# A change to a kernel

A Trainium2 kernel in Tile. Each change is traced through the code before it is run; then its result is given, and at the end why.

## The inputs

From the reference program:

~~~python
D_MODEL = 1024
BATCH = 1
SEQ = 256
DEPTH = 4
GRID_W = 64
CTX_LEN = 256
N_MIXERS = 3
N_A = (DEPTH + 2) // 3
N_B = (DEPTH + 1) // 3
N_C = DEPTH // 3
N_MOD = 6
SSD_EXPAND = 2
D_INNER = SSD_EXPAND * D_MODEL
SSD_HEADDIM = 64
SSD_HEADS = D_INNER // SSD_HEADDIM
SSD_GROUPS = 4
SSD_HPG = SSD_HEADS // SSD_GROUPS
SSD_STATE = 128
SSD_CONV_W = 5
SSD_CHUNK = 128
SSD_CONV_DIM = D_INNER + 2 * SSD_GROUPS * SSD_STATE
SSD_IN_DIM = D_INNER + SSD_CONV_DIM + 2 * SSD_HEADS
ATTN_HEAD_DIM = 64
ATTN_Q_HEADS = D_MODEL // ATTN_HEAD_DIM
ATTN_KV_HEADS = 4
ATTN_GROUP = ATTN_Q_HEADS // ATTN_KV_HEADS
ATTN_WINDOW = 128
ATTN_BLOCK = 128
ATTN_BAND = ATTN_BLOCK + 2 * ATTN_WINDOW
ATTN_QKV_DIM = (ATTN_Q_HEADS + 2 * ATTN_KV_HEADS) * ATTN_HEAD_DIM
ROPE_BASE = 10000.0
ROPE_FREQS = ATTN_HEAD_DIM // 4
GMLP_WIDTH = 2 * D_MODEL
GMLP_GROUPS = 8
GMLP_GROUP_DIM = GMLP_WIDTH // GMLP_GROUPS
GMLP_CHUNK = 128
FFN_HIDDEN = -(-8 * D_MODEL // (3 * 256)) * 256
~~~

The reference program's inputs, by name, type and shape:

~~~text
x: float32 [1, 256, 1024]
c: float32 [1, 1024]
ctx: float32 [1, 256, 1024]
c_ctx: float32 [1024]
w_mod: float32 [4, 1024, 6144]
b_mod: float32 [4, 6144]
norm_g: float32 [4, 2, 1024]
final_g: float32 [1024]
ssd_w_in: float32 [2, 1024, 5184]
ssd_conv_w: float32 [2, 5, 3072]
ssd_conv_b: float32 [2, 3072]
ssd_a_log: float32 [2, 2, 32]
ssd_dt_bias: float32 [2, 2, 32]
ssd_d: float32 [2, 32]
ssd_norm_w: float32 [2, 2048]
ssd_w_out: float32 [2, 2048, 1024]
attn_w_qkv: float32 [1, 1024, 1536]
attn_sink: float32 [1, 16]
attn_w_o: float32 [1, 1024, 1024]
gmlp_w_in: float32 [1, 1024, 4096]
gmlp_ln_g: float32 [1, 2048]
gmlp_ln_b: float32 [1, 2048]
gmlp_w_s: float32 [1, 8, 128, 128]
gmlp_b_s: float32 [1, 8, 128]
gmlp_w_out: float32 [1, 2048, 1024]
ffn_w_in: float32 [4, 1024, 5632]
ffn_w_out: float32 [4, 2816, 1024]
~~~

## The kernel

This version passes the check below. Parts that the changes do not touch are left out, as marked.

~~~python
from contextlib import ExitStack
import numpy as np
import concourse.bass as bass
import concourse.tile as tile
from concourse import mybir
from concourse._compat import with_exitstack
F32 = mybir.dt.float32
F32R = mybir.dt.float32r
BF16 = mybir.dt.bfloat16
I32 = mybir.dt.int32
AF = mybir.ActivationFunctionType
ALU = mybir.AluOpType
AX = mybir.AxisListType
PSUM = bass.MemoryType.PSUM
P = 128
D = 1024
KD = D // P
T = 512
HT = 256
DEPTH = 4
DI = 2048
NH = 32
FH = 2816
NF = FH // P
FPARTS = (8, 7, 7)
CTX, LAT = 0, 1
NEG = -3.0e38
LOG1P_TERMS = 8
DT_LEAST = 1.0e-37
RAW_BUFS = 3
PIECE = 512
NORM_LEAD = 1000
POOL_ROWS = 1
SG_BUFS = 2
SS_BUFS = {"E": 2, "W": 4, "xw": 3, "yt": 3, "st": 5, "bt": 2, "ct": 3, "xt": 3, "bm": 1, "cu": 1, "cl": 1}
SS_TURN = (
# ... lines 37 to 39 left out
SS_OUT = ((0, 0), (0, 1), (1, 0), (1, 1)) + tuple((hv, m) for m in range(2, 8) for hv in range(2))
EARLY = 2
MOD_RATE = 3
OUT_POOL = 1
MOD_EARLY = 2
GQP = (0, 1)
XWA = tuple((d, c) for d in range(2) for c in range(4))
XWP = ((), ((1, 3),))
XGP = (0, 0)
WEP = ((), ())
LOP = (1, 1)
SHARE = ((0, 5), (0, 6), (0, 7))
SHARE_LO = 1
YT_MM = 0
YP_LATE = 0
YT_COPY = 1
SLOTS = ((2,) * 9 + (1,) * 4 + (2, 1, 1), (4, 4, 4, 4, 2, 2, 2, 2))
TSP = ((), ())
QF_BUFS = 7
P4_BUFS = 4
SOFT_AHEAD = 3
SC_MM = (3,)
SC_FROM = 4
SPLIT_BUFS = 4
TAIL_POOL = (5, 7)
C_BMOD = 0
C_NG = C_BMOD + DEPTH * 48
C_FG = C_NG + DEPTH * 16
C_CW = C_FG + 8
C_CB = C_CW + 2 * 5 * 24
C_NW = C_CB + 2 * 24
C_LG = C_NW + 2 * 16
C_LB = C_LG + 16
C_CV = C_LB + 16
C_DTB = C_CV + 16
NPAR = C_DTB + 2
PAD = 16
K_ID, K_ONE = 0, 128
NK0 = 256
K_LE, K_GE, K_GT, K_LT = 256, 384, 512, 640
# ... lines 80 to 82 left out
K_SG, K_CM = 1664, 2304
NKALL = 2560
def half(h):
    return slice(h * HT, (h + 1) * HT)
class Builder:
    def __init__(self, ctx, tc, ap):
        self.ctx, self.tc, self.nc, self.ap = ctx, tc, tc.nc, ap
        nc = self.nc
        pool = lambda name, bufs=1, **kw: ctx.enter_context(tc.tile_pool(name=name, bufs=bufs, **kw))
        self.cp = pool("cp")
        self.sp = pool("sp", 2)
        self.wp = pool("wp")
# ... lines 95 to 99 left out
        self.par = cp.tile([P, NPAR + PAD], F32, name="par")[:, :NPAR]
        nc.sync.dma_start(self.par, ap["pars"])
        self.k0 = cp.tile([P, NK0], F32, name="k0")
# ... lines 103 to 105 left out
        self.h = [cp.tile([P, KD, HT], F32, name=f"h{i}") for i in range(2)]
# ... lines 107 to 110 left out
        self.a_hi = self.a_lo = None
        self.acc, self.sqlast = {}, None
        self.plan = []
        self.ready = {}
        self.emitted = 0
        self.ahead = 2
        self.lo_eng = nc.vector
        self.lo_alt = None
    def chunk(self, src, n, narrow=False):
        self.plan.append((src, n, bool(narrow)))
        return len(self.plan) - 1
    def load(self, src, n):
        raw = self.wp.tile([P, 1024], F32, tag="raw", name="raw", bufs=RAW_BUFS)
        self.nc.sync.dma_start(raw[:, :n], src)
        return raw
    def pump(self, upto):
        nc = self.nc
        while self.emitted < min(upto + 1, len(self.plan)):
# ... lines 129 to 132 left out
            hi, lo = (
                self.wp.tile([P, 1088], F32R, tag=f"{nm}{i}", name=f"{nm}{i}", bufs=1)[:, s : s + 1024]
# ... lines 135 to 143 left out
    def get(self, idx):
        self.pump(idx + self.ahead)
        return self.ready.pop(idx)
    def mm3(self, out, wh, wl, xh, xl, first, last):
        nc = self.nc
        nc.tensor.matmul(out, wh, xh, start=first, stop=False)
        nc.tensor.matmul(out, wh, xl, start=False, stop=False)
        self.last_mm = nc.tensor.matmul(out, wl, xh, start=False, stop=last).ins
# ... lines 152 to 170 left out
    def product(self, w, ks, rhs, mcols, t0, t1, epi):
        hi, lo = w
        acc = self.pm.tile([P, 512], F32, tag="mm", name="mm")
        o = acc[:mcols, : t1 - t0]
        for j, k in enumerate(ks):
            xh, xl = rhs(k, slice(t0, t1))
            sl = slice(j * mcols, (j + 1) * mcols)
            self.mm3(o, hi[:, sl], lo[:, sl], xh, xl, j == 0, j == len(ks) - 1)
        epi(t0, t1, o)
    def rhs_a(self, k, sl):
        return self.a_hi[:, k, sl], self.a_lo[:, k, sl]
    def split(self, hi, lo, src, scale=None):
        nc = self.nc
        if scale is None:
            nc.scalar.copy(hi, src)
            nc.vector.tensor_tensor(out=lo, in0=src, in1=hi.bitcast(F32), op=ALU.subtract)
        else:
            nc.scalar.activation(hi, src, AF.Identity, scale=scale)
            nc.vector.scalar_tensor_tensor(lo, src, scale, hi.bitcast(F32), ALU.mult, ALU.subtract)
    def rsqrt(self, v, n, mul, add, root=None):
        nc, sp = self.nc, self.sp
        x = sp.tile([P, 8], F32, tag="rq_x", name="rq_x")[:, :n]
        nc.vector.tensor_scalar(x, v, mul, add, ALU.mult, ALU.add)
        y = sp.tile([P, 8], F32, tag="rq_y", name="rq_y")[:, :n]
        t = sp.tile([P, 8], F32, tag="rq_t", name="rq_t")[:, :n]
# ... lines 196 to 198 left out
        else:
            nc.vector.tensor_scalar(t.bitcast(I32), x.bitcast(I32), 1, None, ALU.arith_shift_right)
            nc.vector.tensor_scalar(y.bitcast(I32), t.bitcast(I32), -1.0, float(0x5F3759DF), ALU.mult, ALU.add)
        for _ in range(3 if root is None else 1):
            nc.vector.tensor_tensor(out=t, in0=y, in1=y, op=ALU.mult)
            nc.vector.scalar_tensor_tensor(t, t, -0.5, x, ALU.mult, ALU.mult)
            nc.vector.scalar_tensor_tensor(y, t, 1.5, y, ALU.add, ALU.mult)
        return y
    def to_row(self, out, r, n):
        for i in range(n):
            self.nc.tensor.matmul(
                out[:, i * P : (i + 1) * P], r[:, i : i + 1].to_broadcast([P, P]), self.ident, start=True, stop=True
            )
    def sq(self, hf, m, first, adder=None, apart=False):
        nc = self.nc
        src = self.h[hf][:, m, :]
        if first:
            self.acc[hf] = self.sp.tile([P, HT], F32, tag=f"sqacc{hf}", name="sqacc", bufs=1)
            nc.scalar.activation(self.acc[hf], src, AF.Square)
        else:
            t = self.sp.tile([P, HT], F32, tag="sqt", name="sqt", bufs=2)
            nc.scalar.activation(t, src, AF.Square)
            if apart:
                self.sqlast = t
                return
            eng = adder or (nc.vector if m >= KD - 2 else nc.gpsimd)
            eng.tensor_tensor(out=self.acc[hf], in0=self.acc[hf], in1=t, op=ALU.add)
    def resid(self, m, hf, src, g, last, apart=False):
        h = self.h[hf][:, m, :]
        self.nc.vector.scalar_tensor_tensor(h, src, g[:, hf, m : m + 1], h, ALU.mult, ALU.add)
        if last:
            self.sq(hf, m, m == 0, apart=apart)
    def rms(self, *hfs, root=None):
        nc = self.nc
        st = self.ps.tile([P, 512], F32, tag="s", name="st")
        n = 2 * len(hfs)
        for i in range(n):
            parts = [self.acc[hfs[i // 2]]] + ([self.sqlast] if self.sqlast is not None else [])
            for t in parts:
                nc.tensor.matmul(
                    st[:, i : i + 1], t[:, (i % 2) * P : (i % 2 + 1) * P], self.ones[:, 0:1],
                    start=t is parts[0], stop=t is parts[-1],
                )
        return self.rsqrt(st[:, 0:n], n, 1.0 / D, 1e-6, root)
    def rms_row(self, *hfs, root=None):
        r = self.rms(*hfs, root=root)
        row = self.ps.tile([P, 512], F32, tag="s", name="row")
        self.to_row(row, r, 2 * len(hfs))
        return row
    def new_a(self):
        self.a_hi = self.ap_.tile([P, KD, T], F32R, tag="a_hi", name="a_hi")
        self.a_lo = self.ap_.tile([P, KD, T], F32R, tag="a_lo", name="a_lo")
    def norm(self, hf, A, S):
        with self.tc.high_priority(NORM_LEAD):
            self.norm_(hf, A, S)
    def norm_(self, hf, A, S):
        self.norm_tiles(hf, A, S, self.rms_row(hf)[:, :HT], range(KD))
    def norm_tiles(self, hf, A, S, row, ks):
        nc = self.nc
        for k in ks:
            a, b = A[:, hf, k : k + 1], S[:, hf, k : k + 1]
            t = self.sp.tile([P, HT], F32, tag="nt", name="nt", bufs=2)
            nc.vector.scalar_tensor_tensor(t, self.h[hf][:, k, :], a, row, ALU.mult, ALU.mult)
            hi = self.a_hi[:, k, half(hf)]
            nc.scalar.activation(hi, t, AF.Identity, bias=b)
            nc.vector.scalar_tensor_tensor(self.a_lo[:, k, half(hf)], t, b, hi.bitcast(F32), ALU.add, ALU.subtract)
    def norm_shared(self, hf, A, S, rows, k):
        nc = self.nc
        t = self.sp.tile([P, HT], F32, tag="sqt", name="ns", bufs=2)
        nc.gpsimd.tensor_tensor(out=t, in0=self.h[hf][:, k, :], in1=rows, op=ALU.mult)
        nc.scalar.activation(t, t, AF.Identity, bias=S[:, hf, k : k + 1], scale=A[:, hf, k : k + 1])
        hi, lo = self.a_hi[:, k, half(hf)], self.a_lo[:, k, half(hf)]
        nc.scalar.copy(hi, t)
        (nc.gpsimd if SHARE_LO else nc.vector).tensor_tensor(out=lo, in0=t, in1=hi.bitcast(F32), op=ALU.subtract)
    def raw_start(self, mod):
        self.new_a()
        for i in range(2):
            self.split(self.a_hi[:, :, HT + i], self.a_lo[:, :, HT + i], mod[:, 3, LAT, :])
    def raw_tile(self, m, mod):
        self.split(self.a_hi[:, m, :HT], self.a_lo[:, m, :HT], self.h[LAT][:, m, :], mod[:, 4, LAT, m : m + 1])
    def mod_finish(self, layer, seg, ks=slice(0, 8)):
        nc = self.nc
        m = self.mod[layer][:, seg, :, ks]
        n = ks.stop - ks.start
        c0 = C_BMOD + layer * 48 + seg * 8
        b = self.par[:, c0 + ks.start : c0 + ks.stop]
        nc.vector.tensor_tensor(out=m, in0=m, in1=b.unsqueeze(1).to_broadcast([P, 2, n]), op=ALU.add)
        if seg in (1, 4):
            c0 = C_NG + (layer * 2 + (seg == 4)) * 8
            g = self.par[:, c0 + ks.start : c0 + ks.stop]
            nc.vector.scalar_tensor_tensor(m, m, 1.0, g.unsqueeze(1).to_broadcast([P, 2, n]), ALU.add, ALU.mult)
    def mod_alloc(self, layer):
        self.mod[layer] = self.cp.tile([P, 6, 2, 8], F32, tag="mod", name="mod", bufs=2)
    def mod_first(self, layer, pool):
        nc, m = self.nc, self.mod[layer]
        src = self.ap["w_mod0"][:, : 2 * D].rearrange("k (s c) -> k s c", s=2)
        for hb in range(2):
            acc = self.ps.tile([P, 512], F32, tag="s", name="macc")
            for j in range(KD):
                if j % 2 == 0:
                    w2 = pool.tile([P, 4, 512], F32, tag="xg", name="mw", bufs=4)
                w = w2[:, 2 * (j % 2) : 2 * (j % 2) + 2, :]
                nc.sync.dma_start(w, src[j * P : (j + 1) * P, :, hb * 512 : (hb + 1) * 512])
                for q in range(4):
                    mm = nc.tensor.matmul(
                        acc[32 * q : 32 * q + 32, :256], self.cm[:, j, :], w[:, q // 2, (q % 2) * 256 : (q % 2 + 1) * 256],
                        start=(j == 0), stop=(j == KD - 1), tile_position=(0, 32 * q),
                    )
                if j < KD - 1:
                    yield mm.ins
            rows = self.sp.tile([P, HT], F32, tag="nt", name="rows", bufs=2)
            nc.vector.tensor_copy(rows, acc[:, :256])
            tp = self.pt.tile([P, 2, P], F32, tag="t", name="mtp")
            for i in range(2):
# ... lines 313 to 323 left out
    def mod_steps(self, layer, segs):
        nc = self.nc
        acc = self.ps.tile([P, 512], F32, tag="s", name="macc")
        for j in range(KD):
            for s in range(2):
                c0 = segs[s] * 1024
                w = self.load(self.ap["w_mod0"][j * P : (j + 1) * P, c0 : c0 + 1024], 1024)
                for q in (2 * s, 2 * s + 1):
                    nc.tensor.matmul(
                        acc[32 * q : 32 * q + 32, :], self.cm[:, j, :], w[:, (q % 2) * 512 : (q % 2 + 1) * 512],
                        start=(j == 0), stop=(j == KD - 1), tile_position=(0, 32 * q),
                    )
            if j < KD - 1:
                yield
        rows = self.wp.tile([P, 1024], F32, tag="raw", name="rows", bufs=RAW_BUFS)[:, :512]
        nc.vector.tensor_copy(rows, acc)
        tp = self.pt.tile([P, 4, P], F32, tag="t", name="mtp")
        for i in range(4):
            nc.tensor.transpose(tp[:, i, :], rows[:, i * P : (i + 1) * P], self.ident)
        m = self.mod[layer]
        tv = tp.rearrange("p i (q r) -> p q i r", q=4)
        for s in range(2):
            for v in range(2):
                nc.vector.tensor_copy(
                    m[:, segs[s], v, :].rearrange("p (a i) -> p a i", a=2), tv[:, 2 * s : 2 * s + 2, :, v]
                )
        for s in range(2):
            self.mod_finish(layer, segs[s])
        yield
    def mod_vector(self, layer, t, w, junk, after):
        nc = self.nc
        seg, j = t // 8, t % 8
        ld = nc.sync.dma_start(w, self.ap["w_modT"][layer, t])
        if after is not None:
            self.tc.add_manual_dep(
                ld.ins, after.ins.name, mybir.DependencyInfo(mybir.DependencyClass.Sync, mybir.DependencyReason.DATA),
                reason="spread over the products",
            )
        for v in range(2):
            nc.vector.scalar_tensor_tensor(
                junk, w, 1.0, self.cb[:, v, :], ALU.mult, ALU.mult, accum_out=self.mod[layer][:, seg, v, j : j + 1]
            )
        if j == 7:
            self.mod_finish(layer, seg)
    def mod_operand(self, cb):
        nc = self.nc
        self.cb = cb
        for v, n in enumerate(("c_ctx", "c")):
            nc.sync.dma_start(cb[:, v, :], self.ap[n].partition_broadcast(P))
        cv = cb.rearrange("p v n -> p (v n)")
        nc.scalar.activation(cv, cv, AF.Silu)
    def ffn(self, layer, toks, bg=(), mid=None):
# ... lines 376 to 379 left out
        bg = list(bg)
        raw = {}
        nmt = 2 * NF - 8
        step = -4
        done = 0
        after = None
        with (
            tc.tile_pool(name="ffn", bufs=1, reuse_waits="tile") as fp,
            tc.tile_pool(name="ffr", bufs=1, reuse_waits="tile") as rp,
        ):
            t0 = 0
            for pi, np_ in enumerate(FPARTS):
                ids = self.ffn_ids[layer][pi]
                hid, gate = {}, {}
                def epi(m, a, b, o):
                    nonlocal step, done, after
                    i = m // 2
                    if m % 2 == 0:
                        if (i, "g") not in gate:
                            gate[i, "g"] = fp.tile([P, T], F32, tag="sg", name="sg", bufs=3)
                        after = nc.scalar.activation(gate[i, "g"][:, a:b], o, AF.Silu)
                    else:
                        s = gate[i, "g"]
                        nc.vector.tensor_tensor(out=s[:, a:b], in0=s[:, a:b], in1=o, op=ALU.mult)
                        keep(i, s[:, a:b], a, b)
                    step += 1
                    while i < np_ - 2 and done < len(bg) and done * nmt < step * len(bg):
                        bg[done](after)
                        done += 1
                def keep(i, s, a, b):
                    if i not in hid:
                        hid[i] = (
                            fp.tile([P, T], F32R, tag="hh", name="hh", bufs=FPARTS[0] + 2),
                            fp.tile([P, T], F32R, tag="hl", name="hl", bufs=FPARTS[0] + 2),
                        )
                    self.split(hid[i][0][:, a:b], hid[i][1][:, a:b], s)
                def epi_raw(m, a, b, o):
                    if pi == 0 and m == 0:
                        raw["r"] = self.rms(LAT)
                        raw["o"] = o
                        return
                    if pi == 0 and m == 1:
                        row = self.ps.tile([P, 512], F32, tag="s", name="row")
                        self.to_row(row, raw["r"], 2)
                        raw["row"] = rp.tile([P, HT], F32, name="rawrow")
                        nc.scalar.copy(raw["row"], row[:, :HT])
                        raw_one(0, raw.pop("o"))
                    raw_one(m, o)
                def raw_one(m, o):
                    i = m // 2
                    t = rp.tile([P, HT], F32, tag="sg", name="sg", bufs=4)
                    c = rp.tile([P, 1], F32, tag="sc", name="sc", bufs=4)
                    nc.vector.tensor_copy(c, o[:, HT + 1 : HT + 2])
                    nc.vector.tensor_tensor(out=t, in0=o[:, :HT], in1=raw["row"], op=ALU.mult)
                    if m % 2 == 0:
                        nc.scalar.activation(t, t, AF.Silu, bias=c)
                        gate[i, "g"] = t
                    else:
                        nc.vector.scalar_tensor_tensor(t, t, c, gate[i, "g"], ALU.add, ALU.mult)
                        keep(i, t, HT, T)
# ... lines 440 to 443 left out
                def rhs_h(k, sl):
                    return hid[k][0][:, sl], hid[k][1][:, sl]
                fin = pi == len(FPARTS) - 1
                def epi_o(m, a, b, o):
                    for hf in hfs:
                        lo, hi_ = max(a, hf * HT), min(b, (hf + 1) * HT)
                        if lo < hi_:
                            self.resid(m, hf, o[:, lo - a : hi_ - a], mod[:, 5], fin, last and m == KD - 1)
                self.linear(ids[1], range(np_), rhs_h, epi_o, toks=toks, split_last=4 if (fin and not last) else 0,
                            mid=mid if fin else None)
    def ssd(self, layer, jj, lat_only, mid):
        nc, tc = self.nc, self.tc
        with tc.tile_pool(name="ssx", bufs=1, reuse_waits="tile") as xp:
            if layer == 0:
                first = self.mod_first(0, xp)
            self.xg = [xp.tile([P, 4, 512], F32, tag="xg", name=f"xg{g}", bufs=4) for g in range(4)]
            with (
                tc.tile_pool(name="ssc", bufs=1, reuse_waits="tile") as sp,
                tc.tile_pool(name="sss", bufs=1, reuse_waits="tile") as self.ss,
            ):
                if layer == 0:
                    self.cm = sp.tile([P, T], F32, tag="gq", name="cm", bufs=1)[:, :HT].rearrange("p (k c) -> p k c", k=KD)
                    nc.vector.memset(self.cm, 0.0)
                    for v in range(2):
                        nc.vector.tensor_copy(self.cm[:, :, v], self.cs[:, v, :])
# ... lines 469 to 474 left out
                def turn(kk):
                    if kk < len(SS_TURN):
                        gh, gl = (
                            sp.tile([P, T], F32R, tag=t, name=nm, bufs=SS_BUFS[t])
                            for t, nm in zip(SS_TURN[kk], ("gh", "gl"))
                        )
                    else:
                        i = kk - len(SS_TURN)
                        if i % 2 == 0:
                            self.gx = xp.tile([P, 4, 512], F32R, tag="xg", name="gx", bufs=4)
                        gh, gl = (self.gx[:, 2 * (i % 2) + q, :] for q in range(2))
                    sl = slice(c0 * P, T)
                    nw = self.par[:, C_NW + jj * 16 + kk : C_NW + jj * 16 + kk + 1]
                    v = lambda t: t[:, sl].rearrange("p (c t) -> p c t", t=P)
                    self.split(v(gh), v(gl), self.gated(kk, c0), nw)
                    gt[kk] = (gh, gl)
                self.ssd_scan(layer, jj, lat_only, sp, first if layer == 0 else None, turn)
                for kk in range(16):
                    if kk not in gt:
                        turn(kk)
                late = {}
                def row_sums():
                    ssq = self.ps.tile([P, 512], F32, tag="s", name="ssq")
                    for i, c in enumerate(chs):
                        nc.tensor.matmul(
                            ssq[:, i : i + 1], self.gsq[:, c * P : (c + 1) * P], self.ones[:, 0:1], start=True, stop=True
                        )
                    r = self.rsqrt(ssq[:, :n], n, 1.0 / DI, 1e-6)
                    late["r"] = r
                def row_scale():
                    rp = self.ps.tile([P, 512], F32, tag="s", name="rp")
                    self.to_row(rp, late["r"], n)
                    rrow = sp.tile([P, T], F32, tag="st", name="rrow", bufs=SS_BUFS["st"])
                    nc.scalar.copy(rrow[:, c0 * P :], rp[:, : n * P])
                    late["row"] = rrow
                mod = self.mod[layer]
                acc, w = {}, {}
                def part(m, hv, a, b):
                    if hv == 0:
                        acc[m] = self.pm.tile([P, 512], F32, tag="mm", name="mm")[:, : b - a]
                    if (m, hv) not in w:
                        w[m, hv] = self.get(self.ssd_out_ids[jj][m, hv])
                    hi, lo = w[m, hv]
                    for j in range(8):
                        gh, gl = gt[hv * 8 + j]
                        sl = slice(j * P, (j + 1) * P)
                        last = (hv, j) == (1, 7)
                        self.mm3(acc[m], hi[:, sl], lo[:, sl], gh[:, a:b], gl[:, a:b], (hv, j) == (0, 0), last)
                def done(m, a, b):
                    t = sp.tile([P, T], F32, tag="E", name="ot", bufs=SS_BUFS["E"])
                    after = nc.vector.tensor_tensor(out=t[:, a:b], in0=late["row"][:, a:b], in1=acc.pop(m), op=ALU.mult)
                    for hf in hfs:
                        lo, hi_ = max(a, hf * HT), min(b, (hf + 1) * HT)
                        if lo < hi_:
                            self.resid(m, hf, t[:, lo:hi_], mod[:, 2], True)
                    if lat_only:
                        if m == 0:
                            self.raw_start(mod)
                        self.raw_tile(m, mod)
                    for _ in range(MOD_RATE):
                        if bg:
                            bg.pop(0)(after)
                tok = (toks[0][0], T)
                bg = []
                if layer == 0:
                    self.mod_operand(xp.tile([P, 2, D], F32, tag="xg", name="cb", bufs=4))
                    mw = xp.tile([P, 2, D], F32, tag="xg", name="mw", bufs=4)
                    mj = sp.tile([P, D], BF16, tag="gq", name="mj", bufs=1)
                    bg = [lambda after, t=t: self.mod_vector(0, t, mw[:, t % 2, :], mj, after) for t in range(24, 40)]
                    self.lo_alt = nc.gpsimd if OUT_POOL else None
                    for _ in range(MOD_EARLY):
                        bg.pop(0)(None)
                for i, (hv, m) in enumerate(SS_OUT):
                    if not lat_only and m >= 6:
                        break
                    part(m, hv, *tok)
# ... lines 551 to 556 left out
                if not lat_only:
                    for a, b in ((0, HT), (HT, T)):
                        if a:
                            assert not bg
                            self.lo_alt = None
# ... lines 562 to 566 left out
    def start(self, layer, first, ids, epi):
        nc, tc, mod = self.nc, self.tc, self.mod[layer]
        fed = [next(first) for _ in range(KD)]
        self.new_a()
        with tc.issue_after(fed[4]):
            r = self.rms(CTX, LAT)
        with tc.issue_after(fed[6]):
            row = self.ps.tile([P, 512], F32, tag="s", name="row")
            self.to_row(row, r, 4)
        fed = [next(first)]
        self.pump(2)
        rows = []
        for hf in (CTX, LAT):
            rows.append(self.sp.tile([P, HT], F32, tag=f"sqacc{hf}", name="rows", bufs=1))
            nc.scalar.copy(rows[hf], row[:, half(hf)])
        def norm(hf, k):
            if (hf, k) in SHARE:
                self.norm_shared(hf, mod[:, 1], mod[:, 0], rows[hf], k)
            else:
                self.norm_tiles(hf, mod[:, 1], mod[:, 0], row[:, half(hf)], (k,))
        lower, upper = range(KD // 2), range(KD // 2, KD)
        for k in lower:
            for hf in (CTX, LAT):
                norm(hf, k)
        fed += [next(first) for _ in range(KD - 1)]
        acc = [self.pm.tile([P, 512], F32, tag="mm", name="mm") for _ in range(3)]
        acc.append(self.ps.tile([P, 512], F32, tag="s", name="mm"))
        w = []
        def part(m, ks):
            for k in ks:
                sl = slice(k * P, (k + 1) * P)
                self.mm3(acc[m], w[m][0][:, sl], w[m][1][:, sl], *self.rhs_a(k, slice(0, T)), k == 0, k == KD - 1)
        for m in range(4):
            w.append(self.get(ids[m]))
            with tc.issue_after(fed[KD - 1]):
                part(m, lower)
        assert next(first, None) is None
        with tc.high_priority(NORM_LEAD):
            for k in upper:
                for hf in (CTX, LAT):
                    norm(hf, k)
        for m in range(4):
            if m < 2:
                part(m, upper)
            else:
                with tc.issue_after(self.last_mm):
                    part(m, upper)
            epi(m, 0, T, acc[m])
    def ssd_scan(self, layer, jj, lat_only, sp, first, turn_out):
        nc = self.nc
        par = self.par
        tri = sp.tile([P, 4, P], F32, name="tri")
        LE, GE, GT, LT = (tri[:, i, :] for i in range(4))
        bt, ct = {}, {}
        dbc = self.ss.tile([P, NH], F32, name="dbc")
        ids = self.ssd_in_ids[jj]
        self.lo_eng = nc.gpsimd
        al = sp.tile([P, T], F32, tag="cu", name="al", bufs=SS_BUFS["cu"])[:, :64]
        dtm = self.ss.tile([P, 4, 64], F32, name="dtm")
        dam = sp.tile([P, 512], F32, tag="yt", name="dam", bufs=SS_BUFS["yt"])[:, :256].rearrange("p (c h) -> p c h", c=4)
        lnd = sp.tile([P, T], F32, tag="cl", name="lnd", bufs=SS_BUFS["cl"])[:64, :]
        def epi_dt(m, a, b, o):
            t = sp.tile([P, T], F32, tag="E", name="dtx", bufs=SS_BUFS["E"])
            nc.scalar.activation(t[:64, :], o, AF.Identity, bias=par[:64, C_DTB + jj : C_DTB + jj + 1])
            x = self.pt.tile([P, 512], F32, tag="t", name="dtp")[:, :256]
            for c in range(4):
                nc.tensor.transpose(x[:, c * 64 : c * 64 + 64], t[:64, c * P : (c + 1) * P], self.ident[:64, :64])
            u = lambda nm, tag: sp.tile([P, T], F32, tag=tag, name=nm, bufs=SS_BUFS[tag])[:, :256]
# ... lines 635 to 664 left out
            yt = self.pt.tile([P, 512], F32, tag="t", name="ytp")
# ... lines 666 to 669 left out
        def conv(t, a, b, o, dst):
            def w(k):
                c = (C_CW + (jj * 5 + k) * 24 if k < 5 else C_CB + jj * 24) + t
                return par[:, c : c + 1]
# ... lines 674 to 684 left out
            th = sp.tile([P, T], F32, tag="xt", name="th", bufs=SS_BUFS["xt"])[:, a:b]
            nc.scalar.activation(th, y[:, a:b], AF.Tanh)
            nc.vector.scalar_tensor_tensor(y[:, a:b], th, 1.0, y[:, a:b], ALU.add, ALU.mult)
        def epi_x(m, a, b, o):
            xt = sp.tile([P, T], F32, tag="xt", name="xt", bufs=SS_BUFS["xt"])
            conv(m, a, b, o, xt)
            flush()
            turn.append((m, a, b, xt))
        def flush():
            if not turn:
                return
            m, a, b, xt = turn.pop()
            c0, c1 = a // P, b // P
            tp = self.pt.tile([P, 512], F32, tag="t", name="xtp")
            for c in range(c0, c1):
                nc.tensor.transpose(tp[:, c * P : (c + 1) * P], xt[:, c * P : (c + 1) * P], self.ident)
            nc.scalar.copy(
                self.xg[m // 4][:, c0:c1, (m % 4) * P : (m % 4 + 1) * P],
                tp[:, a:b].rearrange("p (c t) -> p c t", t=P),
            )
        def bc(i):
            def epi(m, a, b, o):
                flush()
                tag = ("bt", "ct")[i % 2]
                dst = (bt, ct)[i % 2][i // 2] = sp.tile([P, T], F32, tag=tag, name=tag, bufs=SS_BUFS[tag])
                conv(16 + 4 * (i % 2) + i // 2, a, b, o, dst)
                mod_step()
            self.linear([ids["bc"][i]], range(KD), self.rhs_a, epi, toks=tlat if i % 2 else ((0, T),))
# ... lines 713 to 720 left out
        bg = [self.mod_steps(layer, (2, 5))] if layer == 0 else []
        def mod_step():
            while bg and next(bg[0], self) is self:
                bg.pop(0)
        def step(epi, off):
            def run(m, a, b, o):
                epi(m + off, a, b, o)
                mod_step()
            return run
        self.linear(ids["x"][4:8], range(KD), self.rhs_a, step(epi_x, 4))
        cm = sp.tile([P, T], F32, tag="W", name="cm", bufs=SS_BUFS["W"])[:, : 2 * P]
        nc.sync.dma_start(cm, self.ap["consts"][:, K_CM : K_CM + 2 * P])
        cs = self.ps.tile([P, 512], F32, tag="s", name="cs")[:64, :]
# ... lines 734 to 740 left out
        rest = sp.tile([P, T], F32, tag="W", name="rest", bufs=SS_BUFS["W"])[:64, :]
        def thirds(src, name):
            tags = ("W", "xw", "yt")
            parts = [
                sp.tile([P, T], F32, tag=t, name="part", bufs=SS_BUFS[t])[:64, : T // 2].bitcast(BF16) for t in tags
# ... lines 746 to 750 left out
            out = self.dp.tile([64, 3, T], BF16, tag=name, name=name)
# ... lines 752 to 758 left out
        for d in range(2):
            pe = self.ps.tile([P, 512], F32, tag="s", name="pe")
# ... lines 761 to 764 left out
            ex.append(self.ss.tile([P, 3, 4, 32], F32, name=f"ex{d}"))
# ... lines 766 to 768 left out
        for d in range(2):
            w = self.ss.tile([P, 4, 32], F32, name=f"wdt{d}")
# ... lines 771 to 773 left out
        ks = sp.tile([P, T], F32, tag="E", name="ks", bufs=SS_BUFS["E"])
        nc.sync.dma_start(ks, self.ap["consts"][:, K_SG : K_SG + T])
        kl = sp.tile([P, T], F32, tag="E", name="kl", bufs=SS_BUFS["E"])
        nc.sync.dma_start(kl[:, :P], self.ap["consts"][:, K_SG + T : K_SG + T + P])
        self.sg_t = [self.ss.tile([P, T], BF16, name=f"sgt{i}") for i in range(SG_BUFS)]
        self.sg_s = [self.ss.tile([P, T], BF16, name=f"sgs{i}") for i in range(2)]
# ... lines 780 to 794 left out
    def scan(self, lat_only, sp, bt, ct, dtm, ex, wdt, dbc, GT, ids, turn_out, fill):
# ... lines 796 to 800 left out
        bm, cb, st, mats, parts = {}, {}, {}, {}, {}
        units = [(g, c) for g in range(4) for c in ych]
        def weighted(g, d, c):
            h0 = g * 8
            xw = sp.tile([P, 512], F32, tag="xw", name="xw", bufs=SS_BUFS["xw"])
            (nc.gpsimd if (d, c) in XWP[lat_only] else nc.vector).tensor_tensor(
                out=v3(xw), in0=v3(self.xg[g][:, c, :]), in1=hb(wdt[d][:, c, h0 : h0 + 8]), op=ALU.mult
            )
            return xw
        def advance(g, d, c, prev):
            h0 = g * 8
            xw = weighted(g, d, c)
            u = self.ps.tile([P, 512], F32, tag="s", name="u")
            nc.tensor.matmul(u, bm[g][:, ck(c)], xw, start=True, stop=True)
            n = sp.tile([P, 512], F32, tag="st", name="st", bufs=SS_BUFS["st"])
            if prev is None:
                nc.scalar.copy(n, u)
            else:
                nc.gpsimd.tensor_tensor(out=v3(n), in0=v3(prev), in1=hb(ex[d][:, 2, c, h0 : h0 + 8]), op=ALU.mult)
                nc.vector.tensor_tensor(out=n, in0=n, in1=u, op=ALU.add)
            return n
        def prep(g):
            btp = self.pt.tile([P, 512], F32, tag="t", name="btp")
            for c in range(4):
                nc.tensor.transpose(btp[:, ck(c)], bt[g][:, ck(c)], self.ident)
            bm[g] = sp.tile([P, 512], F32, tag="bm", name="bm", bufs=SS_BUFS["bm"])
            nc.scalar.copy(bm[g], btp)
            if lat_only:
                for d in range(2):
                    u = self.ps.tile([P, 512], F32, tag="s", name="u")
                    for c in (d, 1 - d):
                        nc.tensor.matmul(u, bm[g][:, ck(c)], weighted(g, d, c), start=c == d, stop=c != d)
                    n = st[g, d, 2 + d] = sp.tile([P, 512], F32, tag="st", name="st", bufs=SS_BUFS["st"])
# ... lines 834 to 840 left out
        def prep_c(g):
            cbp = self.ps.tile([P, 512], F32, tag="s", name="cbp")
# ... lines 843 to 845 left out
            cb[g] = sp.tile([P, 512], F32, tag="cu", name="cbs", bufs=SS_BUFS["cu"])
            nc.scalar.copy(cb[g][:, c0 * P :], cbp[:, c0 * P :])
            junk = sp.tile([P, 512], F32, tag="cl", name="junk", bufs=SS_BUFS["cl"])
            dg = self.ss.tile([P, 4], F32, tag="dg", name="dg", bufs=2)
# ... lines 850 to 860 left out
        def prep2(g):
            st[g, 0, 3] = advance(g, 0, 2, st[g, 0, 2])
            st[g, 1, 2] = advance(g, 1, 3, st[g, 1, 3])
        def attend(g, c):
# ... lines 865 to 878 left out
            for hh in range(2):
                hs = g * 8 + hh * 4
                seg = []
                for d in range(2):
                    rows = slice(32 * (2 * hh + d), 32 * (2 * hh + d) + 15)
                    sd = self.ps.tile([P, 512], F32, tag="s", name="seg")
# ... lines 885 to 890 left out
                w = sp.tile([P, 512], F32, tag="W", name="w", bufs=SS_BUFS["W"])
# ... lines 892 to 897 left out
        def heads(g, c, ms):
            yp = self.pt.tile([P, 512], F32, tag="t", name="yp")
            for h in range(8):
                f = 64 * (h % 2)
                nc.tensor.matmul(
                    yp[f : f + 64, ck(h // 2)], self.xg[g][:, c, h * 64 : h * 64 + 64], ms[h // 4][:, ck(h % 4)],
                    start=True, stop=True, tile_position=(0, f),
                )
            return yp
        def combine(g, c):
            h0, xg = g * 8, self.xg[g]
            ms = mats.pop((g, c))
            y = sp.tile([P, 512], F32, tag="yt", name="y", bufs=SS_BUFS["yt"])
# ... lines 911 to 913 left out
            for d, s in terms:
                yo = self.ps.tile([P, 512], F32, tag="s", name="yo")
                nc.tensor.matmul(yo, ct[g][:, ck(c)], s, start=True, stop=True)
                t = sp.tile([P, 512], F32, tag="yt", name="yt", bufs=SS_BUFS["yt"])
# ... lines 918 to 923 left out
        def finish(g, c):
            y, yp, ms = parts.pop((g, c))
            if YP_LATE:
                yp = heads(g, c, ms)
            yt = (self.pm if YT_MM else self.pt).tile([P, 512], F32, tag="mm" if YT_MM else "t", name="gtp")
            for j in range(4):
                nc.tensor.transpose(yt[:, ck(j)], y[:, ck(j)], self.ident)
            if YT_COPY:
                nc.scalar.copy(y, yt)
                nc.vector.tensor_tensor(out=self.xg[g][:, c, :], in0=yp, in1=y, op=ALU.add)
            else:
                nc.vector.tensor_tensor(out=self.xg[g][:, c, :], in0=yp, in1=yt, op=ALU.add)
        c0 = ych[0]
        tn = slice(c0 * P, T)
        def gate(i):
            def epi(m, a, b, zp):
                sz = sp.tile([P, T], F32, tag="xw", name="sz", bufs=SS_BUFS["xw"])[:, a:b]
# ... lines 941 to 944 left out
                if i == 0:
                    self.gsq = sp.tile([P, T], F32, name="gsq")
                    nc.scalar.activation(self.gsq[:, tn].rearrange("p (c t) -> p c t", t=P), v, AF.Square)
                else:
                    q = sp.tile([P, T], F32, name="gq", tag="gq", bufs=1)
# ... lines 950 to 973 left out
        self.lo_alt = None
# ... lines 975 to 979 left out
    def gated(self, kk, c0):
        return self.xg[kk // 4].rearrange("p c (j t) -> p c j t", t=P)[:, c0:, kk % 4, :]
    def attention(self, layer, jj, mid):
# ... lines 983 to 985 left out
        with (
            tc.tile_pool(name="att", bufs=1, reuse_waits="tile") as tp,
            tc.tile_pool(name="ats", bufs=1, reuse_waits="tile") as ts,
        ):
            k2 = ts.tile([P, NK2], F32, name="k2")
# ... lines 991 to 993 left out
            snk = ts.tile([P, 16], F32, name="snk")
            nc.sync.dma_start(snk, self.ap["attn_sink"][jj].partition_broadcast(P))
            nsk = ts.tile([P, 16], F32, name="nsk")
            nc.vector.tensor_scalar(nsk, snk, -1.0, None, ALU.mult)
            vt = tp.tile([P, 4, 256], F32, name="vt")
            K = [
                (tp.tile([P, T], F32R, name=f"kh{g}"), tp.tile([P, T], F32R, name=f"kl{g}")) for g in range(4)
# ... lines 1001 to 1003 left out
            Q = {}
            def rope(dst, a, b, o):
                nc.scalar.copy(dst[:, a:b], o)
                if b <= HT:
                    return
                rp = self.pt.tile([P, 512], F32, tag="t", name="rp")
                nc.tensor.matmul(rp[:, :HT], rot, dst[:, HT:], start=True, stop=True)
                t = ts.tile([P, HT], F32, tag="rt", name="rt", bufs=1)
                nc.vector.tensor_tensor(out=t, in0=rp[:, :HT], in1=sin, op=ALU.mult)
                nc.vector.tensor_tensor(out=dst[:, HT:], in0=dst[:, HT:], in1=cos, op=ALU.mult)
                nc.vector.tensor_tensor(out=dst[:, HT:], in0=dst[:, HT:], in1=t, op=ALU.add)
            kf = [tp.tile([P, T], F32, tag="qf", name=f"kf{m}", bufs=QF_BUFS) for m in range(2)]
            def twice(src, s):
                f = tp.tile([P, T], F32, tag="qf", name="two", bufs=QF_BUFS)
                for i in range(2):
                    nc.sync.dma_start(f[64 * i : 64 * i + 64, :], src[64 * s : 64 * s + 64, :])
                return f
            def epi_k(m, a, b, o):
                rope(kf[m], a, b, o)
                if b <= HT:
                    return
                for s in range(2):
                    f = twice(kf[m], s)
                    kh, kl = K[2 * m + s]
                    nc.scalar.copy(kh, f)
                    nc.vector.tensor_tensor(out=kl[:64, :], in0=f[:64, :], in1=kh[:64, :].bitcast(F32), op=ALU.subtract)
            def epi_q(m, a, b, o):
                qf = tp.tile([P, T], F32, tag="qf", name="qf", bufs=QF_BUFS)
                rope(qf, a, b, o)
                for s in range(2):
                    f = twice(qf, s)
                    q = tp.tile([P, T], F32R, tag="q", name="q", bufs=16)
                    nc.scalar.copy(q, f)
                    nc.vector.tensor_tensor(out=q[64:, :], in0=f[64:, :], in1=q[64:, :].bitcast(F32), op=ALU.subtract)
                    Q[2 * m + s] = q
            wk = [self.get(i) for i in ids["k"]]
            wv = [self.get(i) for i in ids["v"]]
            for hf in (CTX, LAT):
# ... lines 1042 to 1045 left out
                for c in (2 * hf, 2 * hf + 1):
                    vp = self.pm.tile([P, 512], F32, tag="mm", name="vp")
# ... lines 1048 to 1058 left out
            def soft(qt, g):
                nk = 2 if qt < 2 else 4
                w = nk * P
                p4 = tp.tile([P, 4, T], F32, tag="p4", name="p4", bufs=P4_BUFS)
                sm = ts.tile([P, 4], F32, tag="sm", name="sm", bufs=2)
                nm = ts.tile([P, 4, 4], F32, tag="nm", name="nm", bufs=2)
                for r in range(4):
                    hd = 4 * g + r
                    q = Q[hd]
                    if r in SC_MM and (qt, g) not in units[:SC_FROM]:
                        sc = self.pm.tile([P, 512], F32, tag="mm", name="sc")
                    else:
                        sc = self.ps.tile([P, 512], F32, tag="s", name="sc")
# ... lines 1072 to 1097 left out
            def turn(qt, g, kt):
                p4 = probs[qt, g]
                tps = self.pt.tile([P, 512], F32, tag="t", name="tps")
                with tc.issue_after(self.last_mm):
                    for r in range(4):
                        nc.tensor.transpose(tps[:, r * P : (r + 1) * P], p4[:, r, kt * P : (kt + 1) * P], self.ident)
                pt = tp.tile([P, 512], F32, tag="qf", name="pt", bufs=QF_BUFS)
                if kt == 3:
                    nc.vector.tensor_copy(pt, tps)
                else:
                    nc.scalar.copy(pt, tps)
                return pt
            def values(qt, pr, pt0):
                nk = len(pt0)
                pv = self.pm.tile([P, 512], F32, tag="mm", name="pv")
# ... lines 1113 to 1137 left out
            def epi_o(m, a, b, o):
                for hf in (CTX, LAT):
                    lo, hi_ = max(a, hf * HT), min(b, (hf + 1) * HT)
                    if lo < hi_:
                        self.resid(m, hf, o[:, lo - a : hi_ - a], mod[:, 2], True)
            self.linear(ids["o"], range(KD), self.rhs_a, epi_o, split_last=4, mid=mid)
    def gmlp(self, layer, jj, mid):
# ... lines 1145 to 1147 left out
        with (
            tc.tile_pool(name="gml", bufs=1, reuse_waits="tile") as gp,
            tc.tile_pool(name="gms", bufs=1, reuse_waits="tile") as gs,
        ):
            wst = gp.tile([P, 8, P], F32, name="wst")
            bsb = gp.tile([P, 8, P], F32, name="bsb")
            nc.sync.dma_start(bsb, self.ap["gmlp_b_s"][jj].rearrange("g t -> (g t)").partition_broadcast(P).rearrange("p (g t) -> p g t", g=8))
            rsb = gp.tile([P, 8, P], F32, name="rsb")
            nc.sync.dma_start(wst, self.ap["w_sT"][jj])
            for q in range(2):
                rp = self.ps.tile([P, 512], F32, tag="s", name="rsp")
# ... lines 1159 to 1162 left out
            v = [gp.tile([P, DI], F32, tag="v", name=f"v{c}", bufs=4) for c in range(4)]
            bst = [gs.tile([P, 4, 6], F32, tag="bst", name=f"bst{c}", bufs=4) for c in range(4)]
            for q in range(4):
                wz = [self.get(i) for i in ids["v"][q]]
                for c in range(4):
                    vp = self.pm.tile([P, 512], F32, tag="mm", name="vp")
# ... lines 1169 to 1178 left out
            for c in range(4):
                mv = gs.tile([P, 2], F32, tag="mv", name="mv", bufs=2)
# ... lines 1181 to 1185 left out
            for hv in range(2):
                gt = {}
                for jl in range(8):
                    j = hv * 8 + jl
                    def epi_u(m, a, b, o, j=j, jl=jl):
                        u = gp.tile([P, T], F32, tag="u", name="u", bufs=2)
                        nc.scalar.activation(u, o, AF.Gelu)
                        g = j // 2
                        sv = self.ps.tile([P, 512], F32, tag="s", name="sv")
# ... lines 1195 to 1199 left out
                        bt = gs.tile([P, P], F32, tag="bt", name="bt", bufs=2)
# ... lines 1201 to 1203 left out
                        s = gp.tile([P, T], F32, tag="s", name="s", bufs=2)
# ... lines 1205 to 1210 left out
                        gh = gp.tile([P, T], F32R, tag="gh", name="gh", bufs=9)
                        gl = gp.tile([P, T], F32R, tag="gl", name="gl", bufs=9)
# ... lines 1213 to 1215 left out
                def epi_o(m, a, b, o):
                    for hf in (CTX, LAT):
                        lo, hi_ = max(a, hf * HT), min(b, (hf + 1) * HT)
                        if lo < hi_:
                            self.resid(m, hf, o[:, lo - a : hi_ - a], mod[:, 2], hv == 1)
# ... lines 1221 to 1227 left out
        for layer in range(DEPTH):
# ... lines 1229 to 1275 left out
    def build(self):
# ... lines 1277 to 1279 left out
        self.ap_ = self.ctx.enter_context(tc.tile_pool(name="ap", bufs=1))
        self.cs = self.cp.tile([P, 2, KD], F32, name="cs")
# ... lines 1282 to 1286 left out
        def norm1(layer):
            def run():
                self.new_a()
                self.norm(CTX, self.mod[layer][:, 1], self.mod[layer][:, 0])
            return run
        def norm2(layer):
            def run():
                if layer % 3 != 1:
                    self.new_a()
                self.norm(CTX, self.mod[layer][:, 4], self.mod[layer][:, 3])
            return run
        for layer in range(DEPTH):
# ... lines 1299 to 1309 left out
            if not last:
                self.norm(LAT, mod[:, 4], mod[:, 3])
                self.mod_alloc(layer + 1)
                with tc.tile_pool(name="mv", bufs=1, reuse_waits="tile") as mp:
                    self.mod_operand(mp.tile([P, 2, D], F32, name="cb"))
                    def bg(t):
                        def run(after):
                            w = mp.tile([P, D], F32, tag="mw", name="mw", bufs=2)
                            self.mod_vector(layer + 1, t, w, mp.tile([P, D], BF16, tag="mj", name="mj", bufs=1), after)
                        return run
# ... lines 1320 to 1322 left out
        eps = self.sp.tile([P, 1], F32, tag="eps", name="eps", bufs=1)
        nc.vector.memset(eps, 1e-6)
        root = self.sp.tile([P, 1], F32, tag="root", name="root", bufs=1)
        nc.scalar.activation(root, eps, AF.Sqrt)
        row = self.rms_row(LAT, root=eps)
        o = self.ap_.tile([P, KD, HT], F32, tag="a_lo", name="o")
        rows = self.sp.tile([P, HT], F32, tag="nt", name="rows", bufs=2)
# ... lines 1330 to 1340 left out
def body(ctx: ExitStack, tc: tile.TileContext, ap):
    Builder(ctx, tc, ap).build()
# ... lines 1343 to 1370 left out
def lay_out(i):
    g = {n: np.asarray(v) for n, v in i.items()}
    A = np.ascontiguousarray
# ... lines 1374 to 1384 left out
    def st(w, kp=None):
        n, K, M = w.shape
        return A(w.reshape(n, K // P, P, M // P, P).transpose(0, 3, 2, 1, 4)).reshape(n, M // P, P, K)
    def mv(w, width):
        n, K, M = w.shape
        per = 1024 // width
        t = w.reshape(n, K // P // per, per, P, M // width, width).transpose(0, 4, 1, 3, 2, 5)
        return A(t).reshape(n, M // width, K // P // per, P, 1024)
    def half_k(w):
        n, K, M = w.shape
        t = st(w).reshape(n, M // P, P, 2, K // 2).transpose(0, 3, 1, 2, 4)
        return A(t)
# ... lines 1397 to 1428 left out
def kernel(**inputs):
# ... lines 1430 to 1433 left out
    for name, a in lay_out(inputs).items():
        a = np.ascontiguousarray(a)
        arrays["in_" + name] = a
        ap[name] = nc.dram_tensor("in_" + name, a.shape, mybir.dt.from_np(a.dtype), kind="ExternalInput").ap()
    ap["out"] = nc.dram_tensor("out_0", (P, KD, HT), F32, kind="ExternalOutput").ap()
# ... lines 1439 to 1444 left out
~~~

## The check

Each version is built for the chip and then run in the instruction-level simulator with its race detector on. The run must end, and the outputs must be finite and agree with the reference within bounds. A version can fail by a data race, a semaphore race, a deadlock, NaN or inf, wrong values, a read of memory that it has not written, or a refusal by the build. The simulator fills memory that was never written with NaN and refuses most reads of bytes that still belong to an earlier tile. Tile gives a tile its slot at its first write; tiles of one tag take their slots in the order in which the code first writes them, while other ready work may be reordered; a deadlock over slots is found when the kernel is built.

## Change 1, to the kernel above

~~~diff
--- before.py
+++ after.py
@@ -39,9 +39,7 @@
 )
 SS_OUT = ((0, 0), (0, 1), (1, 0), (1, 1)) + tuple((hv, m) for m in range(2, 8) for hv in range(2))
 EARLY = 2
-MOD_RATE = 3
-OUT_POOL = 1
-MOD_EARLY = 2
+MOD_RATE = 2
 GQP = (0, 1)
 XWA = tuple((d, c) for d in range(2) for c in range(4))
 XWP = ((), ((1, 3),))
@@ -522,7 +520,7 @@
                         self.mm3(acc[m], hi[:, sl], lo[:, sl], gh[:, a:b], gl[:, a:b], (hv, j) == (0, 0), last)
                 def done(m, a, b):
                     t = sp.tile([P, T], F32, tag="E", name="ot", bufs=SS_BUFS["E"])
-                    after = nc.vector.tensor_tensor(out=t[:, a:b], in0=late["row"][:, a:b], in1=acc.pop(m), op=ALU.mult)
+                    nc.vector.tensor_tensor(out=t[:, a:b], in0=late["row"][:, a:b], in1=acc.pop(m), op=ALU.mult)
                     for hf in hfs:
                         lo, hi_ = max(a, hf * HT), min(b, (hf + 1) * HT)
                         if lo < hi_:
@@ -531,19 +529,11 @@
                         if m == 0:
                             self.raw_start(mod)
                         self.raw_tile(m, mod)
-                    for _ in range(MOD_RATE):
-                        if bg:
-                            bg.pop(0)(after)
+                    if bg is not None:
+                        for _ in range(MOD_RATE):
+                            next(bg, None)
                 tok = (toks[0][0], T)
-                bg = []
-                if layer == 0:
-                    self.mod_operand(xp.tile([P, 2, D], F32, tag="xg", name="cb", bufs=4))
-                    mw = xp.tile([P, 2, D], F32, tag="xg", name="mw", bufs=4)
-                    mj = sp.tile([P, D], BF16, tag="gq", name="mj", bufs=1)
-                    bg = [lambda after, t=t: self.mod_vector(0, t, mw[:, t % 2, :], mj, after) for t in range(24, 40)]
-                    self.lo_alt = nc.gpsimd if OUT_POOL else None
-                    for _ in range(MOD_EARLY):
-                        bg.pop(0)(None)
+                bg = self.mod_steps(layer, (3, 4)) if layer == 0 else None
                 for i, (hv, m) in enumerate(SS_OUT):
                     if not lat_only and m >= 6:
                         break
@@ -557,8 +547,7 @@
                 if not lat_only:
                     for a, b in ((0, HT), (HT, T)):
                         if a:
-                            assert not bg
-                            self.lo_alt = None
+                            assert bg is None or next(bg, self) is self
                             mid()
                         for hv, m in SS_OUT[i:]:
                             part(m, hv, a, b)
~~~

### Trace

1. The diff, hunk by hunk.
 - Constants: `OUT_POOL` and `MOD_EARLY` go; `MOD_RATE` becomes 2.
 - `done`, multiply: the result is no longer kept as `after`; same operands, engine and tiles.
 - `done`, tail: the `mod_vector` calls become `next(bg, None)` twice per call.
 - `bg` set-up: `cb` and `mw` (tag `xg`), `mj` (tag `gq`) and the `lo_alt` setting go. In comes `self.mod_steps(layer, (3, 4))`: PSUM tags `s` and `t`, SBUF tag `raw`, and reads of `self.cm`.
 - Assertion: `assert bg is None or next(bg, self) is self`; the `lo_alt = None` reset goes.

2. Does any surviving line use a deleted name? `after` was read only by `bg.pop(0)(after)`, now gone. `OUT_POOL` and `MOD_EARLY` had their printed uses in the deleted block. `self.lo_alt` is set to None in `__init__` and again by `self.lo_alt = None` in `scan`, so its reset is not missed. Lines 551 to 556 are left out and are not judged.

3. Does the generator end before the assertion? `mod_steps` yields for j = 0 to 6 and once after `mod_finish`: 8 yields. With m = 0 to 5 finished in the first part of `SS_OUT`, `done` advances it 2 × 6 = 12 times: j = 0, 1 at m = 0; j = 2, 3 at m = 1; j = 6, 7 with the tail at m = 3; exhausted at m = 4. `next(bg, self)` then returns `self`. The assertion closes, taking one `done` per finished m from the omitted lines.

4. Are the right columns of the modulation written? `c0 = segs[s] * 1024` gives 3072 and 4096, within the six segments of 1024, of which segment 5 is already read by `self.mod_steps(layer, (2, 5))`. The old list ran t = 24 to 39, which is segments 3 and 4. `mod_finish` applies the gain for segment 4 as before. Coverage agrees.

5. Are the new PSUM accesses legal? The accumulator is one [P, 512] fp32 tile, 2048 bytes, one bank. Four matmuls per j go to partitions 32q to 32q + 31, each with `start=(j == 0)`. The Trainium skill's PSUM page says a first matmul clears bits over the bank on the quadrants written, so groups in different quadrants do not clear each other. The two `s` iterations hit q = 0, 1 and q = 2, 3. This closes.

6. Who holds the bytes of `self.cm` at the new reads? It is made once, by `self.cm = sp.tile([P, T], F32, tag="gq", name="cm", bufs=1)[:, :HT]`, and written by the memset and two copies before the scan. The tag `gq` has one slot. In the passing code its later readers are `mod_first` and `mod_steps(layer, (2, 5))`, the latter driven by `mod_step()` among the scan's projection epilogues.

7. Who else takes tag `gq`? In `gate(i)`, for every i other than 0: `q = sp.tile([P, T], F32, name="gq", tag="gq", bufs=1)`. This runs inside `self.ssd_scan(...)`, which returns before `bg = self.mod_steps(layer, (3, 4))` is built. The new matmuls `nc.tensor.matmul(acc[...], self.cm[:, j, :], ...)` are therefore written after the first `q`, yet read the tile that held the slot before it.

8. Would `q` overwrite `cm`, making the new matmul a stale read? A tile's release depends on all its accessors, and these now include the matmuls for j = 0 to 7 of the second generator. So `q` cannot receive the slot until the j = 7 matmuls, issued at `done(3)`, have run. The stale read does not occur; the question becomes whether those matmuls can run before any `q` exists.

9. Could the scheduler lift them ahead, as ready work? They need `w = self.load(...)`, tag `raw`, with `RAW_BUFS = 3`. Slots of one tag are taken in code order. The two loads for j = 7 come after the weight chunks for m = 0 to 3, both halves: at least 8 chunks of the output projection, plus those fetched ahead. Each raw tile is freed only when its chunk has been split into an hi/lo pair, and those tiles have `bufs=1` per tag. The number of hi/lo pairs is `SPLIT_BUFS = 4`, used in left-out lines of `pump`. With fewer pairs than outstanding chunks, earlier `part` matmuls must finish first.

10. Can those `part` matmuls finish without `q`? `part(0, 1)` reads `gt[8]` to `gt[15]`. For kk at or beyond `len(SS_TURN)` the operand is `self.gx = xp.tile(..., tag="xg", name="gx", bufs=4)`. All four `xg` slots are held by `self.xg`, so the first `gx` waits for the first of them, likely `xg[0]`, to be released by its readers. Lines 941 to 944 and 950 onward are left out, but the i = 0 branch squares `v` into `gsq`, and `q` is evidently the same square of the gated values for later i. If so, `xg[0]` stays held until the squares for i = 1 to 3 are taken, and they need `q`.

11. A second route closes the same cycle. `done(m)` multiplies by `late["row"]`, made from `row_sums`, which reads `self.gsq`, into which the `q` squares go. Only that multiply frees `acc[m]` in the `mm` PSUM pool, limited by the 8 banks shared with tags `s` and `t`. Weight pairs for later m cannot drain while their accumulators wait.

12. The chain, in order: the first `q` waits for `cm`; `cm` waits for the j = 7 matmuls; these wait for their `raw` slots; those wait for output weights to move into pairs and be consumed; their consumers wait for `gx` tiles and freed accumulators; both wait for `q`. The old block avoided this because `mod_vector` read `self.cb`, a separate tile, and `mj` came after the last `q` in the same tag.

13. Does removing `cb` and `mw` from `xg` relieve anything? They were written after the `gx` tiles, so their absence frees no slot for an earlier `q` or `gx`. The cycle stands.

14. Forecast: sums, segments and quadrants are sound. The deciding access is `self.cm[:, j, :]` in the second `mod_steps`, written after `q` claims the single `gq` slot. The slot cycle should be found at build time. Only an unusually large count of hi/lo pairs could let the matmuls move ahead.

Verdict before the run: it deadlocks (chance of passing: 4 in 100).

### Result

The version deadlocked.

~~~text
DeadlockException: Deadlock detected!
Tile gq_2289 (needed by I-2290, InstActivation from kernel.py::939) is waiting for a slot of tag 'gq' (without tag= or offset=, a tile's tag is its name) of pool 'ssc' (bufs=1); all of that tag's slots are held by cm_149.
Tile gx_3402 (needed by I-3403, InstActivation from kernel.py::186) is waiting for a slot of tag 'xg' of pool 'ssx' (bufs=4); all of that tag's slots are held by xg0_139, xg1_140, xg2_141, xg3_142.
Tile raw_3558 (needed by I-3559, InstDMACopy from kernel.py::122) is waiting for a slot of tag 'raw' (without tag= or offset=, a tile's tag is its name) of pool 'wp' (bufs=3); all of that tag's slots are held by raw_3546, raw_3550, raw_3554.
If the tiles on a line above must be live at the same time, raise bufs= for their tag or give some of them another tag.
  line 1428, in kernel: with tile.TileContext(nc) as tc:
~~~

## Trying a fix

Steps 7, 8 and 12 found it: `gq_2289` waits on `cm_149`, which the late `mod_steps(layer, (3, 4))` still reads; `gx_3402` and `raw_3558` wait behind. That generator needs its own operand, written after the last `q`, in the `gq` turn that `mj` once took.

~~~diff
--- before.py
+++ after.py
@@ -534,4 +534,9 @@
                             next(bg, None)
                 tok = (toks[0][0], T)
+                if layer == 0:
+                    self.cm = sp.tile([P, T], F32, tag="gq", name="cm", bufs=1)[:, :HT].rearrange("p (k c) -> p k c", k=KD)
+                    nc.vector.memset(self.cm, 0.0)
+                    for v in range(2):
+                        nc.vector.tensor_copy(self.cm[:, :, v], self.cs[:, v, :])
                 bg = self.mod_steps(layer, (3, 4)) if layer == 0 else None
                 for i, (hv, m) in enumerate(SS_OUT):
~~~

The first `cm` is released before any `q`, and the rebuilt one needs only the last `q` to finish. Its contents come again from the persistent `self.cs`, and the slot keeps its 2048 bytes. The remaining risk is order: modulation loads share three `raw` slots with the output weights, and `macc` holds one `s` bank from the first `done` to the fourth. Neither appears to wait on later work, so a pass is likely. Chance of passing: 87 in 100.

The patched version passed the check.

The run confirms that the build now finds an order and the values pass; the patched version was not run on a chip. The patch cures the fault and keeps the whole change, at the price of a second memset and two copies that wait for the last `q`. "`gx_3402` and `raw_3558` wait behind" and "released before any `q`" rest partly on left-out lines of `gate` and the scan; the try did not say so.

## Why change 1 failed

The deciding rule is that tiles of a one-slot tag take the slot in code order, each after all accessors of the one before. It comes from the stated Tile behaviour and the message. One link belongs with it: `macc` follows `ssq` and `rp` in tag `s`, so the late reads likely stand behind the squares. Before the change, `mod_steps(layer, (2, 5))` was the last reader of `cm`, presumably before any `q`; segments 3 and 4 read `self.cb`.

On a chip. The build stops while the instructions are being ordered, so no program exists and nothing reaches a chip.

The trace in hindsight. Steps 7 and 8 decided it: the late read keeps the single `gq` slot from `q`. The result settles that, and that `gx` waits while all four `xg` slots are held.

Step 12, "those wait for output weights to move into pairs": the holders `raw_3546`, `raw_3550`, `raw_3554` are 4 ids apart, which fits a tile, a load and two matmuls of `mod_steps`. They are likely modulation weights; if so, the slots wait for the matmuls of `mod_steps` and not for output weights.

Step 14, "Only an unusually large count of hi/lo pairs": more pairs would likely not help, because `macc` follows `ssq` in tag `s` and `ssq` reads `gsq`, which presumably takes in the later squares.

Step 10 ("evidently") and step 11 rested on left-out lines of `gate`; step 9 on `pump`. Step 9 also says "Each raw tile is freed only when its chunk has been split into an hi/lo pair", which is false of the modulation weights: `mod_steps` reads those raw tiles with its own matmuls, and they are freed when these have run. The count in step 3, 8 yields against 12 advances, holds. The patched version passed with `mod_steps` still running in `done`, so no second fault lay behind the slot cycle.

To carry over. When a change adds a later reader to a tile, list the tiles of its tag written between its first write and the new read that need its slot (with one slot, all of them), and check whether the new reader waits for any of them, through data, through the slots and write order of any tag, or through anything else that holds one instruction behind another, such as `issue_after`, a manual dependency or a barrier.
